# A change to a kernel

A Trainium2 kernel in raw Bass. Each change is traced through the code before it is run; then its result is given, and at the end why.

## The inputs

From the reference program:

~~~python
D_MODEL = 1024
BATCH = 1
SEQ = 128
DEPTH = 2
DEC_BATCH = 1
DEC_SEQ = 512
PAST_LEN = 128
GRID_W = 64
N_MIXERS = 2
N_DA = (DEPTH + 1) // 2
N_ML = DEPTH // 2
DA_HEADS = 8
DA_DK = 64
DA_DV = 2 * DA_DK
DA_QK = DA_HEADS * 2 * DA_DK
DA_V = DA_HEADS * DA_DV
ML_HEADS = 4
ML_DK = D_MODEL // 2 // ML_HEADS
ML_DV = D_MODEL // ML_HEADS
ML_QK = ML_HEADS * ML_DK
ML_V = ML_HEADS * ML_DV
ML_GATES = 2 * 2 * ML_HEADS
ML_IN = 2 * ML_QK + 2 * ML_V + ML_GATES
ML_CHUNK = 64
CONV_W = 3
D_FF = 2816
Q_BLOCK = 128
ROPE_THETA = 10000.0
ALPHA = (2 * DEPTH) ** 0.25
BETA = (8 * DEPTH) ** -0.25
EPS = 1e-5
kernel_name = 'hybrid_diffattn_mlstm_dit_step'
~~~

The reference program's inputs, by name, type and shape:

~~~text
x_prompt: float32 [1, 128, 1024]
x_sample: float32 [1, 512, 1024]
c: float32 [1, 1024]
cache_k: float32 [1, 1, 128, 8, 2, 64]
cache_v: float32 [1, 1, 128, 8, 128]
state_C: float32 [1, 1, 2, 4, 128, 256]
state_n: float32 [1, 1, 2, 4, 128]
state_m: float32 [1, 1, 2, 4]
c_ctx: float32 [1024]
ada_w: float32 [2, 1024, 6144]
ada_b: float32 [2, 6144]
ln_g: float32 [2, 2, 1024]
ln_b: float32 [2, 2, 1024]
da_w_qkv: float32 [1, 1024, 3072]
da_lam: float32 [1, 4, 64]
da_subln: float32 [1, 128]
da_w_o: float32 [1, 1024, 1024]
ml_w_in: float32 [1, 1024, 3088]
ml_conv_w: float32 [1, 3, 1024]
ml_conv_b: float32 [1, 1024]
ml_b_gate: float32 [1, 16]
ml_norm_w: float32 [1, 4, 256]
ml_w_out: float32 [1, 1024, 1024]
ffn_w_up: float32 [2, 1024, 5632]
ffn_conv_w: float32 [2, 3, 5632]
ffn_conv_b: float32 [2, 5632]
ffn_w_down: float32 [2, 2816, 1024]
~~~

## The kernel

This version passes the check below. Parts that the changes do not touch are left out, as marked.

~~~python
import math
from contextlib import ExitStack
import numpy as np
import concourse.bass as bass
from concourse import mybir
F32 = mybir.dt.float32
F32R = mybir.dt.float32r
ALU = mybir.AluOpType
ACT = mybir.ActivationFunctionType
AX = mybir.AxisListType
P = 128
D = 1024
# ... lines 13 to 16 left out
TP = CTX + LAT
HALF = TP // 2
DFF = 2816
GH = DFF // P // 2
WMAX = GH * P
DA_HEADS, DK = 8, 64
ML_HEADS, MDK, MDV = 4, 128, 256
# ... lines 24 to 47 left out
V_M0 = V_N0 + 2 * ML_HEADS
V_BG = V_M0 + 2 * ML_HEADS
# ... lines 50 to 53 left out
U_WO = U_QKV + 3 * DA_HEADS
U_FFN0 = U_WO + KT
U_MLIN = U_FFN0 + 2 * (2 * GH + KT)
U_MLOUT = U_MLIN + 6 * ML_HEADS
U_FFN1 = U_MLOUT + KT
U_END = U_FFN1 + 2 * (2 * GH + KT)
# ... lines 60 to 67 left out
PIECES = ((0, 0, L0, 0, 0), (0, L0, HALF, L0, 1), (1, 0, HALF, HALF, 1))
# ... lines 69 to 84 left out
def _ml_uses():
    order = [("a", 0), ("a", 1), ("g", 0)]
    for h in range(ML_HEADS):
# ... lines 88 to 96 left out
        if h + 1 < ML_HEADS:
            order.append(("a", 2 * h + 2))
    order += [("t", 5 * ML_HEADS - 1), ("c", ML_HEADS - 1), ("s", ML_HEADS - 1)]
    return {u: n for n, u in enumerate(order)}
MUSE = _ml_uses()
def _ml_unit(what, h):
    if what in "qk":
        return (0 if h == 0 else 6 * h - 2) + "qk".index(what)
    o = 4 if h < ML_HEADS - 1 else 2
    return 2 + 6 * h + (int(what[1]) if what[0] == "v" else o + int(what[1]))
ML_ORDER = [at for _, at in sorted((_ml_unit(what, h), 6 * h + c) for h in range(ML_HEADS)
                                   for c, what in enumerate(("q", "k", "v0", "v1", "o0", "o1")))]
GCOL = ((0, 4), (32, 12), (64, 0), (96, 8))
def hybrid_step(nc, a, o):
    ctx = ExitStack()
    with ctx:
# ... lines 113 to 122 left out
        whi = [sb(f"whi{k}", [P, WMAX], F32R) for k in range(2)]
# ... lines 124 to 134 left out
        nst = sb("nst", [P, 2, ML_HEADS])
# ... lines 136 to 138 left out
        rs = sb("rs", [P, 2, HALF])
# ... lines 140 to 182 left out
        with ExitStack() as s:
# ... lines 184 to 204 left out
            gq = sb("gq", [P, 16, 2, ML_HEADS], F32, s)
# ... lines 206 to 220 left out
        pj = [ps(f"pj{k}", [P, 2, 512]) for k in range(1)]
        with ExitStack() as s:
            pj.append(ps("pj1", [P, 2, 512], s))
# ... lines 224 to 237 left out
        with ExitStack() as s:
            mS = ps("mS", [P, 2, 512], s)
            mT = ps("mT", [P, 2, 512], s)
            mO = ps("mO", [P, 2, 512], s)
# ... lines 242 to 244 left out
        w_hi, w_lo = sem("w_hi"), sem("w_lo")
        part_used, part_hi, part_lo = sem("part_used"), sem("part_hi"), sem("part_lo")
# ... lines 247 to 261 left out
        sx_ready, mu_done, musq_ready, sq_ready, ss_ready, va_done, var_ready, rstd_ready, rstd_psum, xn_ready = (
            sem(n) for n in ("sx_ready", "mu_done", "musq_ready", "sq_ready", "ss_ready", "va_done", "var_ready", "rstd_ready",
                             "rstd_psum", "xn_ready"))
# ... lines 265 to 277 left out
        (wg_in, wg_clear, tri_in, wgh_ready, wg_ready, g_done, g_copied, ax_ready, ln_ready, lf_ready, a_ready, gm_ready, gx_ready,
         gq_ready, ab_ready, mt_full, mt_free, ms_done, ma_ready, mk_ready, me_ready, mat_hi, mo_full, mo_free,
         msq_ready, mrstd, mconv, msilu, mq_hi, ml_split, mc_hi, c0_in, c0_split, mv_full, mv_hi, mv_lo, c_out, mout_done, sig_ready) = (
            sem(n) for n in (
                "wg_in", "wg_clear", "tri_in", "wgh_ready", "wg_ready", "g_done", "g_copied", "ax_ready", "ln_ready", "lf_ready", "a_ready",
                "gm_ready", "gx_ready", "gq_ready", "ab_ready", "mt_full", "mt_free", "ms_done", "ma_ready", "mk_ready",
                "me_ready", "mat_hi", "mo_full", "mo_free", "msq_ready", "mrstd", "mconv", "msilu", "mq_hi",
# ... lines 285 to 292 left out
        def _(sp):
            sp.dma_start(vec[:, :], a["vecs"]).then_inc(vec_in, 16)
            sp.dma_start(ident[:, :], a["mats"][:, 0]).then_inc(const_in, 16)
            def load(src, pair, k, width, first=False):
                if not first:
                    sp.wait_ge(w_lo, 2 * pair + k - 1)
# ... lines 299 to 367 left out
            load_ffn(0, U_FFN0)
            sp.dma_start(wgf[:, :, :], a["w_gate"]).then_inc(wg_in, 16)
            sp.dma_start(trm[:, :, :], a["mats"][:, 4:6]).then_inc(tri_in, 16)
            for v, at in enumerate(ML_ORDER):
                load(a["w_mlin"][at], (U_MLIN + v) // 2, v % 2, D)
            load_run(a["w_mlout"], U_MLOUT, KT, D)
            load_ffn(1, U_FFN1)
# ... lines 375 to 383 left out
            sp.wait_ge(c_out, 32 * ML_HEADS)
        @block.gpsimd
        def _(pool):
            nc.gpsimd.memset(ones[:, :], 1.0)
            nc.gpsimd.memset(mean_w[:, :], 1.0 / D).then_inc(ones_ready, 1)
            def split_run(base, n, width):
                def body(i):
                    for k in range(2):
                        pool.wait_ge(w_hi, base + 2 * i + k + 1)
                        nc.gpsimd.tensor_tensor(wlo[k][:, 0:width], wraw[k][:, 0:width],
                                                whi[k][:, 0:width].bitcast(F32), ALU.subtract).then_inc(w_lo, 1)
                loop(pool, n // 2, body)
            def split_ffn(base, n, first):
                b = base + 2 * GH + KT
                for j in range(KT):
                    if j == 0:
                        pool.wait_ge(w_lo, base + first + 1)
# ... lines 401 to 407 left out
            def output_lo(src, h_inst, n, early):
# ... lines 409 to 414 left out
                nc.gpsimd.tensor_tensor(wlo[0][:, 0:CUT * P], wraw[0][:, 0:CUT * P], whi[0][:, 0:CUT * P].bitcast(F32),
# ... lines 416 to 419 left out
            def out_split(base, n, width, first):
                for i in range(first, KT):
# ... lines 422 to 424 left out
                    nc.gpsimd.tensor_tensor(wlo[k][:, c0:width], wraw[k][:, c0:width],
                                            whi[k][:, c0:width].bitcast(F32), ALU.subtract).then_inc(w_lo, 1)
# ... lines 427 to 446 left out
            def split_one(v, width):
                pool.wait_ge(w_hi, v + 1)
                nc.gpsimd.tensor_tensor(wlo[v % 2][:, 0:width], wraw[v % 2][:, 0:width],
                                        whi[v % 2][:, 0:width].bitcast(F32), ALU.subtract).then_inc(w_lo, 1)
# ... lines 451 to 457 left out
            out_split(U_WO, 0, D, 2)
            split_run(U_FFN0, 2, D)
            h_lo(2)
            split_ffn(U_FFN0, 1, 2)
            split_run(U_MLIN, 2, D)
            h_lo(3)
            for j in range(KT):
                split_one(U_MLIN + 2 + j, D)
                residual(j)
            split_run(U_MLIN + 2 + KT, 6 * ML_HEADS - KT, D)
            output_lo(O32m, 4, 1, CUT)
            out_split(U_MLOUT, 2, D, 2)
            split_run(U_FFN1, 2, D)
            h_lo(5)
            split_ffn(U_FFN1, 3, 2)
            pool.wait_ge(mur_ready, 1)
            for j in SIDE:
                x = X[:, j, :]
                nc.gpsimd.tensor_tensor(x, x, ss[:, :], ALU.subtract)
                pool.drain()
                if j == SIDE[0]:
                    pool.wait_ge(rstd_ready, 4)
                nc.gpsimd.tensor_tensor(x, x, rs[:, :, :].rearrange("p a b -> p (a b)"), ALU.mult).then_inc(side_ready, 1)
        @block.tensor
        def _(pe):
            mm = nc.tensor.matmul
            def tile(pair, k, ks, n_k=KT, src=None, pairs=1, read=None, spare=None, terms=(0, 1, 2), weights=None):
                v = 2 * pair + k
                hi, lo = src or (Hh, Hl)
                out = pj[k if pairs == 2 else 0]
                if weights:
                    pe.wait_ge(*weights)
                elif ks[0] == 0 and terms[0] == 0:
                    pe.wait_ge(w_lo, v + 1)
                if ks[0] == 0 and terms[0] == 0:
                    if read is None and (not isinstance(v, int) or v > 0):
                        read = (pj_copied, v)
                    if read:
                        pe.wait_ge(*read)
                for j in ks:
                    wh, wl = (w[:, j * P:(j + 1) * P] for w in spare or (whi[k], wlo[k]))
                    for n in terms:
                        w, x = ((wh, hi), (wl, hi), (wh, lo))[n]
                        for c in range(2):
                            last = mm(out[:, c, 0:HALF], w, x[:, j, c * HALF:(c + 1) * HALF],
                                      start=(j == 0 and n == 0), stop=(j == n_k - 1 and n == 2))
                if ks[-1] == n_k - 1 and terms[-1] == 2:
                    last.then_inc(tile_done, 1)
                return last
            FULL = range(KT)
            def first_pair(pair, ready, base, inst, js=FULL, reads=((), ())):
                for j in js:
                    pe.wait_ge(h_hi, KT * inst + j + 1)
                    for k in range(2):
                        tile(pair, k, [j], pairs=2, read=reads[k], terms=(0, 1))
                    pe.wait_ge(ready, base + j + 1)
                    for k in range(2):
                        tile(pair, k, [j], pairs=2, terms=(2,))
            def block(b, n, out, conds, bufs, landed, used, at):
                for kp in range(4):
                    u = at + kp
                    pe.wait_ge(landed[u % len(bufs)], 16 * (u // len(bufs) + 1))
                    for r in range(2):
                        g = 32 * ((2 * kp + r) % 4)
                        last = mm(out[g:g + 32, :], conds[:, 2 * kp + r, PAD - 2 * b:PAD - 2 * b + 32], bufs[u % len(bufs)][:, r, :],
                                  start=(b == 0 and kp < 2), stop=(b == n - 1 and kp >= 2))
                    last.then_inc(used, 1)
            def ada_block(n):
                k = 0 if n < 4 else 1
                block(n - 4 * k, 6 if k else 4, prow[k], conda, awr, aw_landed, aw_used, 4 * n)
            def ada_turn(k):
                pe.wait_ge(row_copied, k + 1)
                w = 12 if k else 8
                for q in range(4):
                    last = mm(pmod[k][:, q, 0:w], arow[:, q * P:(q + 1) * P], pick[:, 0:w], start=True, stop=True)
                last.then_inc(row_turned, 1)
            def ffn_block(n):
                block(n % RUN, RUN, pfrow, condf, fwr, fw_landed, fw_used, 4 * n)
            def ffn_turn(half):
                pe.wait_ge(frow_copied, half + 1)
# ... lines 538 to 543 stand in the diff
                    pe.wait_ge(rstd_psum, n)
                for c in range(2):
                    mm(st_mu[:, c, 0:HALF], mean_w[:, :], sx[:, c * HALF:(c + 1) * HALF], start=True, stop=False)
                pe.wait_ge(ss_ready, ADDS * (n + 1))
                for c in range(2):
                    mm(st_va[:, c, 0:HALF], mean_w[:, :], ss[:, c * HALF:(c + 1) * HALF], start=True, stop=False)
                pe.wait_ge(pj_added, 2 + KT * (RUNS[n] + 1))
                for c in range(2):
                    last = mm(st_mu[:, c, 0:HALF], mean_w[:, :], X[:, LAST, c * HALF:(c + 1) * HALF], start=False, stop=True)
                last.then_inc(mu_done, 1)
                pe.wait_ge(sq_ready, KT * (n + 1))
                for c in range(2):
                    last = mm(st_va[:, c, 0:HALF], mean_w[:, :], sqj[LAST % 2][:, c * HALF:(c + 1) * HALF], start=False, stop=True)
                last.then_inc(va_done, 1)
            def ffn(layer, base, h_inst):
                for half in range(2):
                    b = base + half * (2 * GH + KT)
                    def up(i, spare=None):
                        for k in range(2):
                            tile(b // 2 + i, k, FULL, pairs=2, read=(pj_copied, copied + 2 * i + k - 1), spare=None if k else spare)
                    copied, added = 3 * DA_HEADS + (2 * layer + half) * 2 * GH + layer * 6 * ML_HEADS, KT * (1 + 2 * layer + half + layer)
                    pe.wait_ge(pj_added, added + 2)
                    if half == 0:
                        first_pair(b // 2, h_ready, KT * h_inst, (0, 2, 3, 5)[h_inst])
                        up(1, (wnh, wnl))
                    else:
                        up(0)
                        up(1)
                    if layer:
                        with pe.Fori(2, GH) as i:
                            up(i)
                    else:
                        if half == 0:
                            pe.wait_ge(cond_padded, 2)
                        for i in range(2, 2 + RUN):
                            up(i)
                            ffn_block(RUN * half + i - 2)
                        up(9)
                        ffn_turn(half)
                        up(10)
                    def down(i):
                        for k in range(2):
                            tile((b + 2 * GH) // 2 + i, k, range(GH), GH, (Gh, Gl), pairs=2, read=(pj_added, added + 2 * i + k + 1))
                    d = (b + 2 * GH) // 2
                    for k, js in ((0, range(GH - 1)), (1, range(4)), (0, (GH - 1,)), (1, range(4, GH))):
                        for j in js:
                            pe.wait_ge(g_ready, GH * (2 * layer + half) + j + 1)
                            tile(d, k, [j], GH, (Gh, Gl), pairs=2, read=(pj_copied, copied + 2 * GH - 1 + k))
                    with pe.Fori(1, KT // 2) as i:
                        down(i)
            pe.wait_ge(ones_ready, 1)
            pe.wait_ge(cond_padded, 1)
            for n in range(4):
                ada_block(n)
            ada_turn(0)
            def qkv(v, ks):
                tile(v // 2, v % 2, ks)
            def scores(h, st):
                idx, par, i = 5 * h + st, h % 2, QT[st]
                if idx > 0:
                    pe.wait_ge(exp_ready, idx)
                if idx == 1:
                    pe.wait_ge(mods_ready, 1)
                if i == 4:
                    pe.wait_ge(qk_ready, 2 * h + 2)
                    spans = [(0, C0, C0 + CTX, 0), (640, C0, C0 + CTX, 1)]
                    q0 = C0
                else:
                    spans = [(512, L0 + 512, KW, 0), (0, L0, L0 + 512, 0), (1024, L0 + 384, KW, 1), (640, L0, L0 + 384, 1)]
                    q0 = L0 + i * P
                for at, k0, k1, m in spans:
                    r = slice(DK * m, DK * (m + 1))
                    if i < 4 and at == 640:
                        pe.wait_ge(sc_part, 4 * h + i + 1)
                    for n, (q, kk) in enumerate(((Qh, Kh), (Qh, Kl), (Ql, Kh))):
                        last = mm(psS[:, at:at + k1 - k0], q[par][r, q0:q0 + P], kk[par][r, k0:k1],
                                  start=(n == 0), stop=(n == 2))
                    if i < 4 and at == 512:
                        last.then_inc(sc_part, 1)
                last.then_inc(sc_done, 1)
# ... lines 624 to 634 left out
            def values_ctx(h):
# ... lines 636 to 639 left out
                for n, (v_, t_) in enumerate(((Vh, Aph), (Vh, Apl), (Vl, Aph))):
                    last = mm(psO[:, 0:CTX], v_[par][:, 5, :], t_[:, :], start=(n == 0), stop=(n == 2))
                last.then_inc(o_full, 1)
            def values_lat(h):
# ... lines 644 to 646 left out
                for c in range(5):
                    for n, (v_, t_) in enumerate(((Vh, Ah), (Vh, Al), (Vl, Ah))):
                        last = mm(psO[:, :], v_[par][:, c, :], t_[:, c, :], start=(c == 0 and n == 0),
                                  stop=(c == 4 and n == 2))
                last.then_inc(o_full, 1)
            def rms(h):
                pe.wait_ge(osq_ready, h + 1)
                t_wait(USE["r", h])
                for c in range(2):
                    last = mm(psT[:, c, 0:HALF], ones[:, :], ss[:, c * HALF:(c + 1) * HALF], start=True, stop=True)
# ... lines 657 to 680 left out
                if prev:
                    values_lat(h - 1)
                scores(h, 1)
                turn_v(h)
                if nxt:
                    qkv(k, [2, 3, 4])
                turn(h, 0)
                if nxt:
                    qkv(k, [5, 6])
                if last:
                    wo([0, 1])
                scores(h, 2)
                if nxt:
                    qkv(k, [7])
                turn(h, 1)
                values_ctx(h)
                if nxt:
                    qkv(v, [0, 1, 2, 3])
                if last:
                    wo([2, 3])
                scores(h, 3)
                if nxt:
                    qkv(v, [4])
                turn(h, 2)
                if nxt:
                    qkv(v, [5, 6, 7])
                if last:
                    wo([4])
                scores(h, 4)
                if nxt2:
                    qkv(q2, [0])
                turn(h, 3)
                if last:
                    wo([5]).then_inc(part_used, 1)
                if nxt2:
                    qkv(q2, [1, 2, 3])
                if prev:
                    rms(h - 1)
                if nxt2:
                    qkv(q2, [4, 5, 6])
            first_pair(0, h_ready, 0, 0)
            ada_block(4)
            ada_block(5)
            qkv(2, [0, 1, 2, 3])
            ada_block(6)
            qkv(2, [4, 5, 6, 7])
            qkv(3, [0, 1])
            ada_block(7)
            qkv(3, [2, 3])
            ada_block(8)
            qkv(3, [4, 5])
            ada_block(9)
            qkv(3, [6])
            ada_turn(1)
            for h in range(DA_HEADS):
                head(h)
            def out_unit(k, ks):
                if k:
                    pe.wait_ge(exp_ready, 5 * DA_HEADS)
                for j in ks:
                    pe.wait_ge(h_hi, KT + j + 1)
                    tile(U_WO // 2, k, [j], pairs=2, read=(pj_added, 2), terms=(0, 1))
                    pe.wait_ge(o_ready, j + 1)
                    tile(U_WO // 2, k, [j], pairs=2, terms=(2,))
            out_unit(1, [0])
            turn(DA_HEADS - 1, 4)
            out_unit(1, [1, 2])
            values_lat(DA_HEADS - 1)
            out_unit(1, [3, 4])
            rms(DA_HEADS - 1)
            out_unit(0, [6])
            out_unit(1, [5, 6])
            def project_rest(base, n, added):
                v = base // 2 + 1
                tile(v, 0, range(CUT), pairs=2, read=(pj_added, added + 3), weights=(part_lo, n + 1))
                tile(v, 0, range(CUT, KT), pairs=2, weights=(w_lo, base + 3))
                tile(v, 1, FULL, pairs=2, read=(pj_added, added + 4))
                with pe.Fori(2, KT // 2) as i:
                    for k in range(2):
                        tile(base // 2 + i, k, FULL, pairs=2, read=(pj_added, added + 2 * i + k + 1))
            first_pair(U_WO // 2, o_ready, 0, 1, js=(7,))
            project_rest(U_WO, 0, 0)
# ... lines 763 to 768 stand in the diff
                if MUSE[use] > 0:
                    pe.wait_ge(mt_free, MUSE[use])
            def unit(what, h, ks, terms=(0, 1, 2)):
                v = U_MLIN + _ml_unit(what, h)
                tile(v // 2, v % 2, ks, read=(pj_copied, MCOP + _ml_unit(what, h)), terms=terms)
            def gates(j, terms):
                for n in terms:
                    x, w = ((Hh, wgh), (Hh, wgl), (Hl, wgh))[n]
                    for c in range(2):
                        last = mm(mS[0:GROWS, c, 0:HALF], w[:, j, :], x[:, j, c * HALF:(c + 1) * HALF],
                                  start=(j == 0 and n == 0), stop=(j == KT - 1 and n == 2))
                return last
            def rows(h, d):
                pe.wait_ge(a_ready, 1)
                m_wait(("a", 2 * h + d))
                r = slice(32 * d, 32 * d + ML_HEADS)
                pick_h = ident[r, 32 * d + h:32 * d + h + 1].to_broadcast([ML_HEADS, P])
                mm(flatT[:, 0:LAT], pick_h, Ar[r, L0:L0 + LAT], start=True, stop=True)
                mm(flatT[:, LAT:LAT + P], pick_h, Ar[r, C0:C0 + CTX], start=True, stop=True).then_inc(mt_full, 1)
            def gate_tables():
                pe.wait_ge(gx_ready, 1)
                m_wait(("g", 0))
                for q, t in enumerate((3, 4, 5)):
                    for i in range(5):
                        c = L0 + i * P if i < 4 else C0
                        at = 64 * (5 * q + i)
                        nc.tensor.transpose(flatT[:, at:at + GR], gr[t][:, c:c + P], ident[0:GR, 0:GR])
                nc.tensor.transpose(flatT[:, 64 * G_WS:64 * G_WS + GR], gr[1][:, C0:C0 + CTX], ident[0:GR, 0:GR]).then_inc(mt_full, 1)
            def m_scores(h, st):
                i = QT[st]
                if st == 0:
                    pe.wait_ge(mk_ready, h + 1)
                if h + st > 0:
                    pe.wait_ge(ma_ready, 5 * h + st)
                q0 = C0 if i == 4 else L0 + i * P
                spans = [(C0, C0 + CTX)] if i == 4 else [(L0, L0 + LAT), (L0 + LAT, L0 + LAT + P + 2)]
                for bank, (k0, k1) in enumerate(spans):
                    for n, (q, kk) in enumerate(((mQh, mKh), (mQh, mKl), (mQl, mKh))):
                        last = mm(mS[:, bank, 0:k1 - k0], q[:, q0:q0 + P], kk[:, k0:k1], start=(n == 0), stop=(n == 2))
                last.then_inc(ms_done, 1)
            def m_turn(h, st):
                pe.wait_ge(ma_ready, 5 * h + st + 1)
                m_wait(("t", 5 * h + st))
                for c in range(1 if st == 0 else 6):
                    last = nc.tensor.transpose(flatT[:, c * P:(c + 1) * P], mA[:, c * P:(c + 1) * P], ident[:, :])
                last.then_inc(mt_full, 1)
            def m_turn_v(h, w):
                pe.wait_ge(pj_copied, MCOP + _ml_unit(f"v{w}", h) + 1)
                if w:
                    pe.wait_ge(mv_lo, 2 * h + 1)
                elif h > 0:
                    pe.wait_ge(mo_free, 3 * h)
                v = (h32 if h else hOt)[w]
                for c in range(5):
                    col = L0 + c * P if c < 4 else C0
                    last = nc.tensor.transpose(flatO[:, c * P:(c + 1) * P], v[:, col:col + P], ident[:, :])
                last.then_inc(mv_full, 1)
            def m_turn_k(h):
                m_wait(("k", h))
                nc.tensor.transpose(flatT[:, 0:P], h32[1][:, C0:C0 + CTX], ident[:, :]).then_inc(mt_full, 1)
            def m_values(h, part):
                pe.wait_ge(mt_free, MUSE["t", 5 * h + 2 * part] + 1)
                if part == 0:
                    pe.wait_ge(mv_lo, 2 * h + 2)
                if part == 1:
                    pe.wait_ge(c0_split, h + 1)
                if h + part > 0:
                    pe.wait_ge(mo_free, 3 * h + part)
                for w in range(2):
                    dv = slice(w * P, (w + 1) * P)
                    if part == 0:
                        terms = [(mVh[:, 4, dv], mVl[:, 4, dv], mAph[:, :], mApl[:, :])]
                    else:
                        terms = [(mVh[:, c, dv], mVl[:, c, dv], mAh[:, c, :], mAl[:, c, :]) for c in range(4)]
                        terms += [(mCh[:, d, dv], mCl[:, d, dv], mAh[:, 4 + d, :], mAl[:, 4 + d, :]) for d in range(2)]
                    for c, (vh, vl, th, tl) in enumerate(terms):
                        for n, (v_, t_) in enumerate(((vh, th), (vh, tl), (vl, th))):
                            last = mm(mO[:, w, 0:P if part == 0 else 2 * P], v_, t_, start=(c == 0 and n == 0),
                                      stop=(c == len(terms) - 1 and n == 2))
                last.then_inc(mo_full, 1)
            def m_states(h):
                pe.wait_ge(mt_free, MUSE["k", h] + 1)
                m_wait(("n", h))
                for d in range(2):
                    last = mm(mT[:, d, 0:MDV + 2], kw[:, d, :], vc[:, :], start=True, stop=True)
                last.then_inc(mt_full, 1)
            def m_mean(h):
                pe.wait_ge(mo_free, 3 * h + 3)
                m_wait(("c", h))
                for c in range(2):
                    for w in range(2):
                        last = mm(mT[:, c, 0:HALF], ones[:, :], hO[:, w, c * HALF:(c + 1) * HALF], start=(w == 0), stop=(w == 1))
                last.then_inc(mt_full, 1)
            def m_square_sum(h):
                pe.wait_ge(msq_ready, h + 1)
                m_wait(("s", h))
                for c in range(2):
                    for w, sq in enumerate((ss[:, c * HALF:(c + 1) * HALF], rs[:, c, :])):
                        last = mm(mT[:, c, 0:HALF], ones[:, :], sq, start=(w == 0), stop=(w == 1))
                last.then_inc(mt_full, 1)
            def m_head(h):
                prev, last = h > 0, h + 1 == ML_HEADS
                def out(k, ks):
                    for j in ks:
                        pe.wait_ge(o_ready, KT + j + 1)
                        done = tile(U_MLOUT // 2, k, [j], pairs=2, read=(pj_copied, MCOP + 6 * ML_HEADS))
                    return done
                def early(w, ks):
                    unit(f"o{w}" if last else "qk"[w], h if last else h + 1, ks)
                if prev:
                    unit("v0", h, range(0, 5))
                    rows(h, 1)
                    unit("v0", h, range(5, 8))
                    m_scores(h, 0)
                    m_turn(h - 1, 4)
                    unit("v1", h, range(0, 3))
                    m_turn_k(h)
                    unit("v1", h, range(3, 8))
                    m_values(h - 1, 2)
                    m_scores(h, 1)
                    m_turn(h, 0)
                    early(0, range(0, 3))
                    m_turn_v(h, 0)
                    m_mean(h - 1)
                    early(0, range(3, 8))
# ... lines 894 to 899 stand in the diff
                    unit("v1", h, range(4, 8))
                    m_turn_v(h, 0)
                    gate_tables()
                    m_scores(h, 0)
                    early(0, range(0, 2))
                    m_turn_k(h)
                    early(0, range(2, 4))
                    m_turn_v(h, 1)
                    m_scores(h, 1)
                    m_turn(h, 0)
                    early(0, range(4, 8))
                m_scores(h, 2)
                m_turn(h, 1)
                early(1, range(0, 3))
                if prev:
                    m_square_sum(h - 1)
                m_values(h, 0)
                early(1, range(3, 5))
                m_states(h)
                early(1, range(5, 8))
                m_scores(h, 3)
                m_turn(h, 2)
                if last:
                    m_values(h, 1)
                    out(0, range(0, 2))
                    m_scores(h, 4)
                    m_turn(h, 3)
                    out(0, range(2, CUT)).then_inc(part_used, 1)
                    m_turn(h, 4)
                    out(1, range(0, 2))
                    m_values(h, 2)
# ... lines 931 to 936 stand in the diff
                    m_values(h, 1)
                    unit("o0", h, range(4, 8))
                    m_scores(h, 4)
                    m_turn(h, 3)
                    unit("o1", h, FULL)
                    rows(h + 1, 0)
            pe.wait_ge(wg_ready, 1)
            pe.wait_ge(pj_added, 2 + 3 * KT)
            for j in range(KT):
                pe.wait_ge(h_hi, KT * 3 + j + 1)
                gates(j, (0, 1))
                unit("q", 0, [j], (0, 1))
                pe.wait_ge(h_ready, KT * 2 + j + 1)
                g_last = gates(j, (2,))
                if j == KT - 1:
                    g_last.then_inc(g_done, 1)
                unit("q", 0, [j], (2,))
            unit("k", 0, FULL)
            for h in range(ML_HEADS):
                m_head(h)
            project_rest(U_MLOUT, 1, 3 * KT)
            layer_norm_stats(2)
            ffn(1, U_FFN1, 3)
            layer_norm_stats(3)
        @block.scalar
        def _(act):
            fn = nc.scalar.activation
            def split(pair, k, width=D, guard=True):
                act.wait_ge(w_landed[k], 16 * (pair + 1))
                if guard:
                    act.wait_ge(tile_done, 2 * pair + k - 1)
                nc.scalar.copy(whi[k][:, 0:width], wraw[k][:, 0:width]).then_inc(w_hi, 1)
            def evac(pair, k, dst, pairs=1):
                act.wait_ge(tile_done, 2 * pair + k + 1)
                nc.scalar.copy(dst.rearrange("p (a b) -> p a b", a=2), pj[k if pairs == 2 else 0][:, :, 0:HALF]
                               ).then_inc(pj_copied, 1)
            def h_build(inst, n):
                for j in range(KT):
                    act.wait_ge(xn_ready, KT * n + j + 1)
                    if j >= 2:
                        act.wait_ge(h_ready, KT * (n + 1) + j - 1)
                    for t0, t1, m in SPANS:
                        fn(h32[j % 2][:, t0:t1], X[:, j, t0:t1], ACT.Identity, scale=la[:, j, m:m + 1], bias=lb[:, j, m:m + 1])
                    act.drain()
                    nc.scalar.copy(Hh[:, j, :], h32[j % 2][:, :]).then_inc(h_hi, 1)
            def square(n, j):
                act.wait_ge(pj_added, 2 + KT * RUNS[n] + j + 1)
                if j >= 2:
                    act.wait_ge(ss_ready, ADDS * n + max(1, j - 2))
                fn(sqj[j % 2][:, :], X[:, j, :], ACT.Square).then_inc(sq_ready, 1)
            def layer_norm(n):
                nc.scalar.preload_act_table_set("natural_log_exp_and_others")
                act.wait_ge(mu_done, n + 1)
                fn(rs[:, :, :], st_mu[:, :, 0:HALF], ACT.Square).then_inc(musq_ready, 1)
                act.wait_ge(var_ready, n + 1)
                fn(rs[:, :, :].rearrange("p a b -> p (a b)"), sx[:, 0:TP], ACT.Ln)
                act.drain()
                fn(rs[:, :, :], rs[:, :, :], ACT.Exp, scale=-0.5).then_inc(rstd_ready, 1)
                act.drain()
                nc.scalar.copy(st_va[:, :, 0:HALF], rs[:, :, :]).then_inc(rstd_psum, 1)
            def part_split(base, n):
                act.wait_ge(w_landed[0], 16 * (base // 2 + 2))
                act.wait_ge(part_used, n + 1)
                nc.scalar.copy(whi[0][:, 0:CUT * P], wraw[0][:, 0:CUT * P]).then_inc(part_hi, 1)
            def acc_tiles(base, n, width, last_width, parted=False):
                for j in range(KT):
                    if parted and j == 0:
                        act.wait_ge(tile_done, base + 1)
                        nc.scalar.copy(whi[0][:, CUT * P:D], wraw[0][:, CUT * P:D]).then_inc(w_hi, 1)
                    elif j < KT - 2:
                        split(base // 2 + j // 2 + 1, j % 2, width)
                    elif last_width:
                        split(base // 2 + KT // 2, j % 2, last_width)
                    square(n, j)
            def out_tiles(base, width=D, last_width=D):
                def body(i):
                    for k in range(2):
                        split(base // 2 + i + 1, k, width)
                loop(act, KT // 2 - 1, body)
                if last_width:
                    for k in range(2):
                        split(base // 2 + KT // 2, k, last_width)
            def ffn(layer, base, last=False):
                for half in range(2):
                    b = base + half * (2 * GH + KT)
                    cnt = (2 * layer + half) * GH
                    def body(i, width=D):
                        if half == 0 and isinstance(i, int) and i == 0:
                            act.wait_ge(w_hi, b + 3)
                        if not isinstance(i, int) or cnt + i > 0:
                            act.wait_ge(conv_ready, 2 * cnt + 2 * i)
                        evac(b // 2 + i, 0, fus[0][:, :], pairs=2)
                        if half or not isinstance(i, int) or i > 0:
                            split(b // 2 + i + 1, 0, width)
                        evac(b // 2 + i, 1, fus[1][:, :], pairs=2)
                        split(b // 2 + i + 1, 1, width)
                        act.wait_ge(conv_ready, 2 * cnt + 2 * i + 1)
                        fn(fsg[:, :], fcv[0][:, :], ACT.Silu).then_inc(silu_ready, 1)
                        act.wait_ge(prod_ready, cnt + i + 1)
                        g = Gh[:, bass.ds(i, 1), :].rearrange("p a t -> p (a t)") if not isinstance(i, int) else Gh[:, i, :]
                        nc.scalar.copy(g, fpr[:, :]).then_inc(g_hi, 1)
                    body(0)
                    with act.Fori(1, GH - 1) as i:
                        body(i)
                    body(GH - 1, WMAX)
# ... lines 1042 to 1123 left out
            def rms(h):
                act.wait_ge(t_full, USE["r", h] + 1)
                fn(rs[:, :, :], psT[:, :, 0:HALF], ACT.Ln, scale=1.0 / P, bias=EPS).then_inc(t_free, 1)
# ... lines 1127 to 1198 left out
            ffn(0, U_FFN0, last=False)
# ... lines 1200 to 1207 left out
            fn(gr[0], mS[0:GR, :, 0:HALF], ACT.Identity, bias=gbias[0:GR, :])
            fn(gr[1], mS[64:64 + GR, :, 0:HALF], ACT.Identity, bias=gbias[64:64 + GR, :]).then_inc(g_copied, 1)
# ... lines 1210 to 1212 left out
            def mevac(what, h, dst):
                v = U_MLIN + _ml_unit(what, h)
# ... lines 1215 to 1244 left out
            def m_out(h, part):
# ... lines 1246 to 1249 left out
                nc.scalar.copy(hO[:, :, at:at + w], mO[:, :, 0:w]).then_inc(mo_free, 1)
# ... lines 1251 to 1258 left out
            def m_k_hi(h):
                n0 = vec[:, V_N0:V_N0 + 2 * ML_HEADS].rearrange("p (d h) -> p d h", d=2)[:, :, h]
# ... lines 1261 to 1263 left out
            def m_v_hi(h, w):
                act.wait_ge(mv_full, 2 * h + w + 1)
                t = mO[:, :, :].rearrange("p a b -> p (a b)")[:, 0:5 * P].rearrange("p (c q) -> p c q", c=5)
# ... lines 1267 to 1285 left out
            def m_rstd(h):
                act.wait_ge(mt_full, MUSE["s", h] + 1)
                fn(rs[:, :, :], mT[:, :, 0:HALF], ACT.Ln, scale=1.0 / MDV, bias=EPS).then_inc(mt_free, 1)
                act.drain()
                fn(rs[:, :, :], rs[:, :, :], ACT.Exp, scale=-0.5).then_inc(mrstd, 1)
# ... lines 1291 to 1294 left out
            def m_head(h):
                prev, last = h > 0, h + 1 == ML_HEADS
# ... lines 1297 to 1341 left out
                if last:
                    act.wait_ge(tile_done, U_MLOUT)
# ... lines 1344 to 1389 left out
            for h in range(ML_HEADS):
                m_head(h)
            part_split(U_MLOUT, 1)
            output_hi(O32m, mout_done, range(6, 8), per=2)
            act.wait_ge(c_out, 32 * ML_HEADS)
            acc_tiles(U_MLOUT, 2, D, D, parted=True)
            layer_norm(2)
            h_build(5, 2)
            ffn(1, U_FFN1, last=True)
# ... lines 1399 to 1406 left out
        def _(dve):
# ... lines 1408 to 1454 left out
            def gated(base, gate, acc):
# ... lines 1456 to 1458 left out
                def tile(j, k):
                    dve.wait_ge(tile_done, base + j + 1)
                    for bank, c0, c1, at, m in PIECES:
                        x = X[:, bass.ds(j, 1), at:at + c1 - c0].rearrange("p a t -> p (a t)")
                        gt = mods[:, bass.ds(gate + j, 1), m]
                        last = stt(out=x, in0=pj[k][:, bank, c0:c1], scalar=gt, in1=x, op0=ALU.mult, op1=ALU.add)
# ... lines 1465 to 1478 left out
            def layer_norm(n):
# ... lines 1480 to 1482 left out
                stt(out=sx2, in0=rs[:, :, :], scalar=-1.0, in1=st_va[:, :, 0:HALF], op0=ALU.mult, op1=ALU.add)
                dve.drain()
                ts(sx[:, 0:TP], sx[:, 0:TP], 0.0, EPS, ALU.max, ALU.add).then_inc(var_ready, 1)
                if n == 3:
                    nc.vector.tensor_copy(ss[:, :].rearrange("p (a b) -> p a b", a=2), st_mu[:, :, 0:HALF]).then_inc(mur_ready, 1)
                tiles = KT if n < 3 else SIDE[0]
                for j in range(tiles + LEAD):
                    if j == LEAD:
                        dve.wait_ge(rstd_psum, n + 1)
                    if j >= LEAD:
                        x = X[:, j - LEAD, :].rearrange("p (a b) -> p a b", a=2)
                        tt(x, x, st_va[:, :, 0:HALF], ALU.mult).then_inc(xn_ready, 1)
                    if j < tiles:
                        x = X[:, j, :].rearrange("p (a b) -> p a b", a=2)
                        tt(x, x, st_mu[:, :, 0:HALF], ALU.subtract)
# ... lines 1498 to 1508 left out
            def ffn(layer, base):
# ... lines 1510 to 1513 left out
                tt(wnl[:, :], wraw[0][:, 0:D], wnh[:, :].bitcast(F32), ALU.subtract).then_inc(w_lo, 1)
                for half in range(2):
# ... lines 1516 to 1519 left out
                    copied = 3 * DA_HEADS + layer * 6 * ML_HEADS + 2 * cnt
# ... lines 1521 to 1683 left out
            ffn(0, U_FFN0)
            def gate_columns():
# ... lines 1686 to 1693 left out
                for d in range(2):
                    r, c = 32 * d, V_M0 + ML_HEADS * d
# ... lines 1696 to 1755 left out
            def gate_tables():
                dve.wait_ge(mt_full, MUSE["g", 0] + 1)
                t = flat.rearrange("p (s d c) -> p s d c", s=16, d=2)
                nc.vector.tensor_copy(gq[:, :, :, :], t[:, :, :, 0:ML_HEADS]).then_inc(mt_free, 1)
# ... lines 1760 to 1827 left out
            def m_k_lo(h):
                n0 = vec[:, V_N0:V_N0 + 2 * ML_HEADS].rearrange("p (d h) -> p d h", d=2)[:, :, h]
# ... lines 1830 to 1832 left out
            def m_v_lo(h, w):
                dve.wait_ge(mv_hi, 2 * h + w + 1)
                t = mO[:, :, :].rearrange("p a b -> p (a b)")[:, 0:5 * P].rearrange("p (c q) -> p c q", c=5)
# ... lines 1836 to 1844 left out
            def m_centre(h):
                dve.wait_ge(mt_full, MUSE["c", h] + 1)
                for w in range(2):
                    x = hO[:, w, :].rearrange("p (a b) -> p a b", a=2)
                    last = stt(out=x, in0=mT[:, :, 0:HALF], scalar=-1.0 / MDV, in1=x, op0=ALU.mult, op1=ALU.add)
                last.then_inc(mt_free, 1)
            def m_final(h):
                gate = h32t if h + 1 == ML_HEADS else sig
                dve.wait_ge(mrstd, h + 1)
# ... lines 1854 to 1861 left out
            def m_head(h):
                prev, last = h > 0, h + 1 == ML_HEADS
# ... lines 1864 to 1902 left out
            for h in range(ML_HEADS):
                m_head(h)
            m_turned(ML_HEADS - 1, 4)
            m_centre(ML_HEADS - 1)
            m_final(ML_HEADS - 1)
            dve.wait_ge(x_ready, 2 * KT)
            coefficients((1, 0), mod(1, 3), mod(1, 4))
            gated(U_MLOUT, NMOD + 2 * KT, True)
            layer_norm(2)
            dve.wait_ge(c_out, 32 * ML_HEADS)
            ffn(1, U_FFN1)
# ... lines 1914 to 1938 left out
def _layout(x):
# ... lines 1940 to 1957 left out
    mlin = [t for h in range(ML_HEADS) for t in (h, ML_HEADS + h, 8 + 2 * h, 9 + 2 * h, 16 + 2 * h, 17 + 2 * h)]
# ... lines 1959 to 1975 left out
_OUTS = {"yT": (P, KT, TP), "cache_kT": (DA_HEADS, P, CTX), "cache_vT": (DA_HEADS, P, CTX),
         "state_C": (2 * ML_HEADS, P, MDV), "state_n": (P, 2 * ML_HEADS), "state_m": (2 * ML_HEADS,)}
def kernel(**inputs):
# ... lines 1979 to 1987 left out
    return (np.ascontiguousarray(y[None, C0:C0 + CTX]), np.ascontiguousarray(y[None, L0:L0 + LAT]),
            np.ascontiguousarray(r["out_cache_kT"].transpose(2, 0, 1)).reshape(1, 1, CTX, DA_HEADS, 2, DK),
            np.ascontiguousarray(r["out_cache_vT"].transpose(2, 0, 1)).reshape(1, 1, CTX, DA_HEADS, 2 * DK),
            r["out_state_C"].reshape(1, 1, 2, ML_HEADS, MDK, MDV), np.ascontiguousarray(r["out_state_n"].T).reshape(1, 1, 2, ML_HEADS, MDK),
            r["out_state_m"].reshape(1, 1, 2, ML_HEADS))
~~~

## The check

Each version is built for the chip and then run in the instruction-level simulator with its race detector on. The run must end, and the outputs must be finite and agree with the reference within bounds. A version can fail by a data race, a semaphore race, a deadlock, NaN or inf, wrong values, a read of memory that it has not written, or a refusal by the build. The simulator fills memory that was never written with NaN and refuses most reads of bytes that still belong to an earlier tile.

## Change 1, to the kernel above

~~~diff
--- before.py
+++ after.py
@@ -538,6 +538,16 @@
                 for q in range(4):
                     last = mm(pfmod[:, q, :], frow[:, q * P:(q + 1) * P], pick[:, :], start=True, stop=True)
                 last.then_inc(frow_turned, 1)
+            def keep_busy(out, v, n):
+                pe.wait_ge(w_lo, v + 1)
+                for c in range(n):
+                    mm(out[:, c % 2, 0:HALF], whi[v % 2][:, 0:P], whi[v % 2][:, 0:HALF], start=True, stop=True)
+            def busy_norm(n, v):
+                keep_busy(pj[0], v, 10)
+                pe.wait_ge(var_ready, n + 1)
+                keep_busy(pj[0], v, 13)
+                pe.wait_ge(rstd_psum, n + 1)
+                keep_busy(pj[0], v, 8)
             def layer_norm_stats(n):
                 pe.wait_ge(sx_ready, LAST * (n + 1))
                 if n:
@@ -763,6 +773,7 @@
             layer_norm_stats(0)
             ffn(0, U_FFN0, 1)
             layer_norm_stats(1)
+            busy_norm(1, U_MLIN)
             flatT = mT[:, :, :].rearrange("p a b -> p (a b)")
             flatO = mO[:, :, :].rearrange("p a b -> p (a b)")
             def m_wait(use):
@@ -894,6 +905,7 @@
                     m_turn_v(h, 1)
                 else:
                     unit("v0", h, FULL)
+                    keep_busy(mO, U_MLIN + 3, 16)
                     rows(h, 0)
                     unit("v1", h, range(0, 4))
                     rows(h, 1)
@@ -931,6 +943,9 @@
                     m_mean(h)
                     out(1, range(2, 6))
                     m_square_sum(h)
+                    keep_busy(mO, U_MLOUT + 1, 8)
+                    pe.wait_ge(mrstd, ML_HEADS)
+                    keep_busy(mO, U_MLOUT + 1, 14)
                     first_pair(U_MLOUT // 2, o_ready, KT, 4, js=(6, 7))
                 else:
                     unit("o0", h, range(0, 4))
~~~

### Trace

1. The hunks in order.
 - Hunk 1 defines `keep_busy(out, v, n)`. It waits on `w_lo`, then issues n matmuls from `whi[v % 2]` columns 0:P and 0:HALF into `out[:, c % 2, 0:HALF]`. It also defines `busy_norm`, which uses `pj[0]` and waits on `var_ready` and `rstd_psum`.
 - Hunk 2 calls `busy_norm(1, U_MLIN)` after `layer_norm_stats(1)`.
 - Hunk 3 puts 16 matmuls into `mO` in head 0, after `unit("v0", h, FULL)`, with v = U_MLIN + 3.
 - Hunk 4 puts 8 matmuls into `mO` in the last head, then a wait `mrstd >= ML_HEADS`, then 14 more, with v = U_MLOUT + 1.
 - Nothing new increments a semaphore.

2. Numbers. KT is 8 and GH is 11. Taking U_QKV as 0 (its line is left out, and `qkv(2, ...)` and `first_pair(0, ...)` agree), U_WO = 24, U_FFN0 = 32, U_MLIN = 92, U_MLOUT = 116 and U_FFN1 = 124. HALF is TP // 2; with CTX 128 and LAT 512 it is 320 if TP has no other part, as `CTX + LAT` says.

3. Legality of the new matmuls. The stationary operand is `whi` [128, 128] and the moving one is [128, 320], both F32R, the pair type that `tile` already mixes. Each output is 320 fp32, or 1280 bytes, in one 2 KiB bank of a [P, 2, 512] tensor. K and M are 128, and the output starts at partition 0. The Trainium skill allows at most 512 fp32 per matmul in one bank, so the shape holds. `whi` is WMAX = 1408 wide, and the splits for w_mlin and w_mlout units write 1024 columns, so columns 0:320 are written.

4. `busy_norm`, weights. v = 92 gives `whi[0]` and the wait `w_lo >= 93`. Pool's `split_run` waits `w_hi >= 93`, subtracts, then increments `w_lo`, so the Scalar write of unit 92 is ordered before the read through Pool. Could unit 94 overwrite `whi[0]` during the fillers? `split` for pair 47, k 0 waits `tile_done >= 93`, which is tile 92 done. That tile follows the fillers on the tensor queue, and matmuls complete in program order. The overwrite is held back.

5. `busy_norm`, can `w_lo` reach 93? Scalar's `acc_tiles` issues unit 92 at j = 6 under `tile_done >= 91`, meaning tile 90, which is in `ffn(0)` before the stats. Pool reaches `split_run(U_MLIN, 2, D)` before `h_lo(3)`, so it needs nothing from the normalised H of instance 3. No cycle appears.

6. `busy_norm`, the banks of `pj[0]`. The last reader is the Vector accumulate of tile 90. `layer_norm_stats(1)` waits `pj_added >= 2 + KT * (RUNS[1] + 1)`. The RUNS line is left out, but that stats call needs X finished after three runs, and the later printed wait is `2 + 3 * KT` = 26. That covers every read of `pj[0]`. Scalar and Vector then work on `st_mu` and `st_va`, which are alive together with pj0 and are separate tensors. The next user is `unit("q", 0, [0], (0, 1))`, same engine, with start=True at j 0. No accumulation group is open in `pj[0]`, so clearing the bits harms nothing.

7. `busy_norm`, the waits. `var_ready >= 2` comes from Vector's `layer_norm(1)`, and `rstd_psum >= 2` from Scalar's. These need `mu_done` and `va_done` at 2, both attached to stats matmuls already issued. Neither needs a later tensor instruction in the printed lines. Each count has one incrementing engine in order, so a threshold has only one meaning.

8. Hunk 3, weights. `_ml_unit("v0", 0)` is 2 and v1 is 3, so v = 95 is the next unit, in `whi[1]`. The wait is `w_lo >= 96`. Unit 95 is split under `tile_done >= 94` (tile 93, already issued). Unit 97 overwrites only after `tile_done >= 96`, which is tile 95, issued after the fillers. The contents are stable.

9. Hunk 3, could `w_lo >= 96` close a cycle? Previously `rows(0, 0)` was issued before that same wait in `unit("v1", ...)`; now the wait comes first. A cycle exists only if Scalar's split of 95, or Pool's `residual(0)` between `split_one` of 94 and 95, waits for the `mt_full` of `rows(0, 0)`. Scalar's lines in `m_head` and the body of `residual` are left out. The printed Pool order is split_one(94), residual(0), split_one(95). No printed line makes either depend on the rows matmuls, so this stays an unproven risk.

10. pj0, mS, mT and mO fill the 8 banks, so mO lies over memory of the earlier stacks: pj1, the stats tensors, the conditioning rows or the attention tensors (`psS`, `psT`, `psO`). The filler comes after the gates loop, which waited `h_hi >= 32`. That needs `xn_ready >= 16`, the last Vector read of `st_va`, which itself follows the subtracts from `st_mu`. The pj1 reads ended by `pj_added >= 26`. The conditioning rows and the attention tensors cannot be alive in these banks unread: pj0, pj1, `st_mu` and `st_va` (two banks each, by their uses) make up eight banks, and the stats have already written theirs. The gate readout on Scalar reads `mS`, another tensor. So the write is ordered after all earlier readers. `m_turn_v(0, 0)` follows on the same engine, and its readers wait on `mv_full`.

11. Hunk 4, weights. v = 117 is `whi[1]`, and `w_lo >= 118` was already required by `out(1, range(0, 2))`, whose ks start at 0. Does the early partial split damage the operand? `part_split` writes only `whi[0]`, which is not read here. Unit 119 waits `tile_done >= 118`, and both tiles 116 and 117 finish in `first_pair(..., js=(6, 7))` after the fillers. Safe.

12. Hunk 4, banks. Open groups exist in `pj[0]` and `pj[1]`. Does `mO` overlap pj1? In the passing code `out(1, range(0, 2))` opens pj1, and then `m_values(h, 2)` writes mO and `m_mean` writes mT before the group closes. Either overlap would ruin the sum, and pj1 and mS are both first in their stacks, so pj1 shares with mS. The Trainium skill says a `first_mm` clears only its own bank and quadrants, so both sums survive. The last reader of mO is Scalar's `m_out` for part 2, and `m_mean(3)` waits `mo_free >= 12` earlier on this queue. `m_centre` and `m_rstd` read mT. No bank conflict.

13. Hunk 4, the wait. `m_rstd(h)` increments `mrstd` once per head, reaching 4 at head 3. It needs `mt_full` from `m_square_sum(3)`, issued just before. Could Scalar be stuck ahead of it? Its printed waits are `tile_done >= 116`, met by tile 115, and later `part_used >= 2`, given by `out(0, range(2, CUT))` already issued. `first_pair` waits for `o_ready` and `h_hi` of tiles 6 and 7, outputs of `m_final(3)`, which waits `mrstd` itself. The new wait is therefore already implied.

14. Afterwards, `layer_norm_stats(2)` writes the shared stats banks on the same tensor queue. Vector and Scalar touch them only after `mu_done` and `va_done`, so the leftover filler values are overwritten under start=True and no reader sees them.

15. Weighing. No certain fault was found. The riskiest new access is the mO filler in head 0, closed by `pe.wait_ge(h_hi, KT * 3 + j + 1)` in the gates loop. The remaining doubt is the earlier wait `w_lo >= 96`, whose Scalar side is left out; a fault there would be a deadlock. The forecast is a pass with unchanged values.

Verdict before the run: it passes the check (chance of passing: 88 in 100).

### Result

The version passed the check. It also gave the right result on a Trainium2 chip.

## Why change 1 passed

A near version failed with a data race:

~~~text
RaceCondition: Single-core race (core 0)
WRITE(whi0) without proper synchronization with prior op READ(whi0) which is PE instruction #7722, but this WRITE is only synchronized with PE instructions through #7714.
Prior Instruction I-9367 :  PE Matmult out=[dt.float32@mO_set+512:[[1024, 128], [1, 320]]] in=[dt.float32r@whi0_set:[[1408, 128], [1, 320]], dt.float32r@whi0_set:[[1408, 128], [1, 128]]] start_tensor_calc=True stop_tensor_calc=True tile_size=(128, 128) tile_position=(0, 0) 
Current Instruction I-12508 : ACT TensorCopy wait:S[part_used]>=2 out=[dt.float32r@whi0_set:[[1408, 128], [1, 768]]] in=[dt.float32@wraw0_set:[[1408, 128], [1, 768]]]  update:S[part_hi]++1
~~~

From that version to this one:

~~~diff
--- before.py
+++ after.py
@@ -772,5 +772,4 @@
             project_rest(U_WO, 0, 0)
             layer_norm_stats(0)
-            busy_norm(0, U_FFN0)
             ffn(0, U_FFN0, 1)
             layer_norm_stats(1)
@@ -945,7 +944,7 @@
                     out(1, range(2, 6))
                     m_square_sum(h)
-                    keep_busy(mO, U_MLOUT, 8)
+                    keep_busy(mO, U_MLOUT + 1, 8)
                     pe.wait_ge(mrstd, ML_HEADS)
-                    keep_busy(mO, U_MLOUT, 14)
+                    keep_busy(mO, U_MLOUT + 1, 14)
                     first_pair(U_MLOUT // 2, o_ready, KT, 4, js=(6, 7))
                 else:
@@ -973,5 +972,4 @@
             project_rest(U_MLOUT, 1, 3 * KT)
             layer_norm_stats(2)
-            busy_norm(2, U_FFN1)
             ffn(1, U_FFN1, 3)
             layer_norm_stats(3)
~~~

The easiest place to break is the filler in the last head, because `part_split` rewrites `whi[0]` early. It waits for `part_used`, which `out(0, range(2, CUT))` raises before the fillers are issued, so `part_used >= 2` says nothing about them.

The near version called `keep_busy(mO, U_MLOUT, 8)`. U_MLOUT is 116, so it read `whi[0]`. The message shows both operands in `whi0`, output at `mO_set+512` (odd `c`), and the Scalar copy I-12508 of 768 columns waiting on `part_used>=2`. The filler reads columns 0:320, inside that range. Scalar was ordered only through #7714, likely the end of `m_square_sum`; #7722 is eight later, likely the last of the eight fillers (`c` = 7).

This version passes `U_MLOUT + 1`, so `v % 2` is 1 and `whi[1]` is read. Its next writer is the split of unit 119, where `act.wait_ge(tile_done, 2 * pair + k - 1)` needs 118. Tiles 116 and 117 finish in `first_pair(..., js=(6, 7))`, after all 22 fillers, and the Trainium skill states that matmuls complete in program order. The rule that decides comes from the code and the message: a writer on another engine to columns of a weight buffer must wait, directly or through other engines, for the last matmul that reads those columns, for a later one, or for an explicit PE drain after it.

The trace in hindsight. The forecast was right. Step 11 decided it: `part_split` "writes only `whi[0]`, which is not read here", and unit 119 waits for `tile_done >= 118`. That is the hazard the near version's message reports.

Step 9 left open a deadlock through `w_lo >= 96`, since the Scalar lines of `m_head` and the body of `residual` are left out; the pass settles that none occurs. Steps 5, 6 and 10 also leaned on left-out lines (Scalar's `ffn` tail, `RUNS`, the stats allocations and the `h_build` calls), and the run reported no race there.

To carry over. When filler matmuls borrow a double-buffered weight as operand, find for that exact slot the next writer and the wait it uses; a slot with an early partial refill (`part_used`) can be overwritten while its sibling is still held by `tile_done`.
